# Row gather for the experts in plain fp32 from a resident normed activation, with the freed SBUF given to one more weight-piece slot in the prefetch ring

A Trainium2 kernel in raw Bass, reviewed for correctness before it was run.

## The reference

~~~python
import jax, jax.numpy as jnp
from jax import lax
import numpy as np
D_MODEL = 1024
BATCH = 1
SEQ = 256
DEPTH = 2
HEAD_DIM = 64
SB_HEADS = (3 * D_MODEL) // (8 * HEAD_DIM)
FOX_HEADS = (3 * D_MODEL) // (8 * HEAD_DIM)
SB_DIM = SB_HEADS * HEAD_DIM
FOX_DIM = FOX_HEADS * HEAD_DIM
POOL_WINDOWS = (2, 4, 8, 16)
POOL_DIM = D_MODEL // 4
POOL_GROUP = POOL_DIM // len(POOL_WINDOWS)
MIX_DIM = SB_DIM + FOX_DIM + POOL_DIM
SPLIT_POINTS = [SB_DIM, 2 * SB_DIM, 3 * SB_DIM,
                3 * SB_DIM + FOX_DIM, 3 * SB_DIM + 2 * FOX_DIM, 3 * SB_DIM + 3 * FOX_DIM,
                3 * SB_DIM + 3 * FOX_DIM + FOX_HEADS]
C_IN = 3 * SB_DIM + 3 * FOX_DIM + FOX_HEADS + POOL_DIM
Q_BLOCK = 128
MEM_LEN = 256
XA_HEADS = 4
XA_HEAD_DIM = D_MODEL // XA_HEADS
D_FF = ((8 * D_MODEL // 3 + 255) // 256) * 256
N_EXPERTS = 8
TOP_K = 2
MOE_BLOCK = 256
N_DENSE = (DEPTH + 1) // 2
N_MOE = DEPTH // 2
EPS = 1e-6
kernel_name = 'hymba_sb_fox_pool_moe_trunk'
def rmsnorm(x, g):
    xf = x.astype(jnp.float32)
    y = xf * lax.rsqrt(jnp.mean(xf * xf, axis=-1, keepdims=True) + EPS)
    return (y * g.astype(jnp.float32)).astype(x.dtype)
def _heads(t, n):
    b, s, _ = t.shape
    return t.reshape(b, s, n, HEAD_DIM).transpose(0, 2, 1, 3)
def _merge_blocks(o):
    nb, b, h, q, dh = o.shape
    return o.transpose(1, 0, 3, 2, 4).reshape(b, nb * q, h * dh)
def stick_breaking_attention(q, k, v):
    _, _, s_len, dh = q.shape
    scale = dh ** -0.5
    s_idx = jnp.arange(s_len)
    def block(i):
        t0 = i * Q_BLOCK
        qb = lax.dynamic_slice_in_dim(q, t0, Q_BLOCK, axis=2)
        z = jnp.einsum('bhqd,bhsd->bhqs', qb, k).astype(jnp.float32) * scale
        t_idx = t0 + jnp.arange(Q_BLOCK)
        mask = s_idx[None, :] < t_idx[:, None]
        log_beta = jax.nn.log_sigmoid(z)
        log_keep = jnp.where(mask, log_beta - z, 0.0)
        later = lax.cumsum(log_keep, axis=3, reverse=True) - log_keep
        w = jnp.where(mask, jnp.exp(log_beta + later), 0.0)
        return jnp.einsum('bhqs,bhsd->bhqd', w.astype(v.dtype), v)
    return _merge_blocks(lax.map(block, jnp.arange(s_len // Q_BLOCK)))
def forgetting_attention(q, k, v, log_f_cum):
    _, _, s_len, dh = q.shape
    scale = dh ** -0.5
    s_idx = jnp.arange(s_len)
    def block(i):
        t0 = i * Q_BLOCK
        qb = lax.dynamic_slice_in_dim(q, t0, Q_BLOCK, axis=2)
        cq = lax.dynamic_slice_in_dim(log_f_cum, t0, Q_BLOCK, axis=2)
        logits = (jnp.einsum('bhqd,bhsd->bhqs', qb, k).astype(jnp.float32) * scale
                  + cq[..., :, None] - log_f_cum[..., None, :])
        t_idx = t0 + jnp.arange(Q_BLOCK)
        mask = s_idx[None, :] <= t_idx[:, None]
        p = jax.nn.softmax(jnp.where(mask, logits, -jnp.inf), axis=-1)
        return jnp.einsum('bhqs,bhsd->bhqd', p.astype(v.dtype), v)
    return _merge_blocks(lax.map(block, jnp.arange(s_len // Q_BLOCK)))
def multiscale_pool(u, pool_w, pool_scale):
    _, s_len, _ = u.shape
    pos = jnp.arange(s_len)
    outs = []
    for g, win in enumerate(POOL_WINDOWS):
        ug = u[..., g * POOL_GROUP:(g + 1) * POOL_GROUP].astype(jnp.float32)
        cs = jnp.cumsum(ug, axis=1)
        cs_prev = jnp.pad(cs, ((0, 0), (win, 0), (0, 0)))[:, :s_len]
        count = jnp.minimum(pos + 1, win).astype(jnp.float32)[None, :, None]
        r = ((cs - cs_prev) / count - ug).astype(u.dtype)
        outs.append(r @ pool_w[g])
    return jnp.concatenate(outs, axis=-1) * pool_scale
def hybrid_mixer(hn, w_in, b_forget, pool_w, pool_scale, w_out):
    proj = hn @ w_in
    sq, sk, sv, fq, fk, fv, f_logit, u = jnp.split(proj, SPLIT_POINTS, axis=-1)
    sb = stick_breaking_attention(_heads(sq, SB_HEADS), _heads(sk, SB_HEADS), _heads(sv, SB_HEADS))
    log_f = jax.nn.log_sigmoid((f_logit + b_forget).astype(jnp.float32))
    log_f_cum = jnp.cumsum(log_f, axis=1).transpose(0, 2, 1)
    fox = forgetting_attention(_heads(fq, FOX_HEADS), _heads(fk, FOX_HEADS), _heads(fv, FOX_HEADS), log_f_cum)
    pool = multiscale_pool(u, pool_w, pool_scale)
    return jnp.concatenate([sb, fox, pool], axis=-1) @ w_out
def memory_cross_attention(hn, mn, wq, wkv, wo):
    b, s_len, _ = hn.shape
    m_len = mn.shape[1]
    q = (hn @ wq).reshape(b, s_len, XA_HEADS, XA_HEAD_DIM)
    k, v = jnp.split(mn @ wkv, 2, axis=-1)
    k = k.reshape(b, m_len, XA_HEADS, XA_HEAD_DIM)
    v = v.reshape(b, m_len, XA_HEADS, XA_HEAD_DIM)
    logits = jnp.einsum('bqhd,bmhd->bhqm', q, k).astype(jnp.float32) * (XA_HEAD_DIM ** -0.5)
    p = jax.nn.softmax(logits, axis=-1)
    o = jnp.einsum('bhqm,bmhd->bqhd', p.astype(v.dtype), v).reshape(b, s_len, D_MODEL)
    return o @ wo
def swiglu(h, w_gate, w_up, w_down):
    return (jax.nn.silu(h @ w_gate) * (h @ w_up)) @ w_down
def moe_swiglu(h, router_w, w_gate, w_up, w_down):
    b, s_len, d = h.shape
    xf = h.reshape(-1, d)
    n_tok = xf.shape[0]
    n_pairs = n_tok * TOP_K
    logits = (xf @ router_w).astype(jnp.float32)
    top_val, top_idx = lax.top_k(logits, TOP_K)
    gates = jax.nn.softmax(top_val, axis=-1)
    e_flat = top_idx.reshape(-1)
    tok_flat = jnp.repeat(jnp.arange(n_tok), TOP_K)
    g_flat = gates.reshape(-1)
    order = jnp.argsort(e_flat)
    e_s, tok_s, g_s = e_flat[order], tok_flat[order], g_flat[order]
    counts = jnp.bincount(e_flat, length=N_EXPERTS)
    padded = ((counts + MOE_BLOCK - 1) // MOE_BLOCK) * MOE_BLOCK
    start = jnp.cumsum(counts) - counts
    pend = jnp.cumsum(padded)
    pstart = pend - padded
    dest = pstart[e_s] + (jnp.arange(n_pairs) - start[e_s])
    n_blocks = -(-n_pairs // MOE_BLOCK) + N_EXPERTS
    n_rows = n_blocks * MOE_BLOCK
    buf_tok = jnp.zeros((n_rows,), jnp.int32).at[dest].set(tok_s.astype(jnp.int32))
    buf_g = jnp.zeros((n_rows,), jnp.float32).at[dest].set(g_s)
    blk_e = jnp.clip(jnp.searchsorted(pend, jnp.arange(n_blocks) * MOE_BLOCK, side='right'), 0, N_EXPERTS - 1)
    xs = xf[buf_tok].reshape(n_blocks, MOE_BLOCK, d)
    def expert_block(args):
        xb, e = args
        return swiglu(xb, w_gate[e], w_up[e], w_down[e])
    ys = lax.map(expert_block, (xs, blk_e)).reshape(n_rows, d)
    ys = ys * buf_g[:, None].astype(ys.dtype)
    out = jnp.zeros((n_tok, d), h.dtype).at[buf_tok].add(ys)
    return out.reshape(b, s_len, d)
def setup_inputs(seed: int = 0) -> dict:
    key = jax.random.key(seed)
    ks = jax.random.split(key, 26)
    f32 = jnp.float32
    def nrm(k, shape, fan_in):
        return jax.random.normal(k, shape, f32) * (fan_in ** -0.5)
    def gain(k, shape):
        return 1.0 + 0.05 * jax.random.normal(k, shape, f32)
    return {
        'x': jax.random.normal(ks[0], (BATCH, SEQ, D_MODEL), f32),
        'mem': jax.random.normal(ks[1], (BATCH, MEM_LEN, D_MODEL), f32),
        'mix_norm_pre': gain(ks[2], (DEPTH, D_MODEL)),
        'mix_norm_post': gain(ks[3], (DEPTH, D_MODEL)),
        'w_in': nrm(ks[4], (DEPTH, D_MODEL, C_IN), D_MODEL),
        'b_forget': 2.0 + 0.5 * jax.random.normal(ks[5], (DEPTH, FOX_HEADS), f32),
        'pool_w': nrm(ks[6], (DEPTH, len(POOL_WINDOWS), POOL_GROUP, POOL_GROUP), POOL_GROUP),
        'pool_scale': 1.0 + 0.1 * jax.random.normal(ks[7], (DEPTH, POOL_DIM), f32),
        'w_out': nrm(ks[8], (DEPTH, MIX_DIM, D_MODEL), MIX_DIM),
        'xa_norm_pre': gain(ks[9], (DEPTH, D_MODEL)),
        'xa_norm_post': gain(ks[10], (DEPTH, D_MODEL)),
        'mem_norm': gain(ks[11], (DEPTH, D_MODEL)),
        'xa_wq': nrm(ks[12], (DEPTH, D_MODEL, D_MODEL), D_MODEL),
        'xa_wkv': nrm(ks[13], (DEPTH, D_MODEL, 2 * D_MODEL), D_MODEL),
        'xa_wo': nrm(ks[14], (DEPTH, D_MODEL, D_MODEL), D_MODEL),
        'ffn_norm_pre': gain(ks[15], (DEPTH, D_MODEL)),
        'ffn_norm_post': gain(ks[16], (DEPTH, D_MODEL)),
        'dense_w_gate': nrm(ks[17], (N_DENSE, D_MODEL, D_FF), D_MODEL),
        'dense_w_up': nrm(ks[18], (N_DENSE, D_MODEL, D_FF), D_MODEL),
        'dense_w_down': nrm(ks[19], (N_DENSE, D_FF, D_MODEL), D_FF),
        'router_w': nrm(ks[20], (N_MOE, D_MODEL, N_EXPERTS), D_MODEL),
        'moe_w_gate': nrm(ks[21], (N_MOE, N_EXPERTS, D_MODEL, D_FF), D_MODEL),
        'moe_w_up': nrm(ks[22], (N_MOE, N_EXPERTS, D_MODEL, D_FF), D_MODEL),
        'moe_w_down': nrm(ks[23], (N_MOE, N_EXPERTS, D_FF, D_MODEL), D_FF),
    }
def reference(x, mem, mix_norm_pre, mix_norm_post, w_in, b_forget, pool_w, pool_scale, w_out,
              xa_norm_pre, xa_norm_post, mem_norm, xa_wq, xa_wkv, xa_wo,
              ffn_norm_pre, ffn_norm_post, dense_w_gate, dense_w_up, dense_w_down,
              router_w, moe_w_gate, moe_w_up, moe_w_down):
    h = x
    for i in range(DEPTH):
        a = hybrid_mixer(rmsnorm(h, mix_norm_pre[i]), w_in[i], b_forget[i], pool_w[i], pool_scale[i], w_out[i])
        h = h + rmsnorm(a, mix_norm_post[i])
        c = memory_cross_attention(rmsnorm(h, xa_norm_pre[i]), rmsnorm(mem, mem_norm[i]),
                                   xa_wq[i], xa_wkv[i], xa_wo[i])
        h = h + rmsnorm(c, xa_norm_post[i])
        hn = rmsnorm(h, ffn_norm_pre[i])
        j = i // 2
        if i % 2 == 0:
            f = swiglu(hn, dense_w_gate[j], dense_w_up[j], dense_w_down[j])
        else:
            f = moe_swiglu(hn, router_w[j], moe_w_gate[j], moe_w_up[j], moe_w_down[j])
        h = h + rmsnorm(f, ffn_norm_post[i])
    return h
_drawn_inputs = setup_inputs
def setup_inputs(seed=0):
    import zlib
    import numpy as np
    out = dict(_drawn_inputs(seed))
    spreads = {}
    factors = {}
    for name, (base, spread) in spreads.items():
        noise = np.random.default_rng([zlib.crc32(name.encode()), seed]).standard_normal(out[name].shape)
        drawn = base * np.exp(spread * noise) if base else spread * noise
        out[name] = __import__('jax').numpy.asarray(drawn.astype(out[name].dtype))
    for name, factor in factors.items():
        out[name] = (out[name] * factor).astype(out[name].dtype)
    return out
~~~

## The kernel before

This version passed the check below.

Parts that the change does not touch are left out, as marked.

~~~python
from contextlib import ExitStack, nullcontext
import numpy as np
import concourse.bass as bass
from concourse import mybir
ALU = mybir.AluOpType
ACT = mybir.ActivationFunctionType
AX_X = mybir.AxisListType.X
F32 = mybir.dt.float32
F32R = mybir.dt.float32r
I32 = mybir.dt.int32
U32 = mybir.dt.uint32
P = 128
D = 1024
SEQ = 256
DEPTH = 2
KT = D // P
TT = SEQ // P
HD = 64
HEADS = 6
MIX = HEADS * HD
PAIRS = HEADS // 2
XH = 4
XHD = D // XH
FF = 2816
FFC = 256
STEPS = FF // FFC
FPS = FFC // P
EXPERTS = 8
WINDOWS = (2, 4, 8, 16)
PAD = WINDOWS[-1]
SMALL_DMAS = 2 + DEPTH * len(WINDOWS)
HALF = 512
BANKS = 8
LOW = -1.0e30
TRI = P + SEQ
RAW = 6
SPLIT = 3
ADDED = 2 * SPLIT + 4
PIECE = KT * FFC
PIECE_DMAS = 1
NORMS = 7
PIECES = 30
MIXER = 3 * STEPS
HALF_BLOCK = P // 2
QUARTER = P // 4
HALVES = 4
HALF_PIECE = PIECE // 2
WIDE = 2 * FFC
WIDE_STEPS = 6
GROUPS = 4
UNITS = ((1, 0, 6), (0, 0, 3), (3, 0, 6), (0, 3, 6), (2, 0, 6), (6, 0, 6), (5, 0, 3), (4, 0, 6), (5, 3, 6), (7, 0, 6))
COUNT_UNITS = len(UNITS)
STEPS_BEFORE = [sum(stop - start for _, start, stop in UNITS[:u]) for u in range(COUNT_UNITS + 1)]
STRAIGHT_OF = (3, 1, 1, 0, 0, 3, 1, 0)
STRAIGHT = {u: STRAIGHT_OF[expert] for u, (expert, _, _) in enumerate(UNITS)}
WIDE_SLOTS = {3: P + P // 4, 4: SEQ}
MOST = {0: QUARTER, 1: HALF_BLOCK, 2: P, **WIDE_SLOTS}
AT_START, BEHIND_TURN, BEHIND_XO, BEHIND_DENSE, BEHIND_LOGITS = 12, 16, 26, 42, 8
ROW_PAIRS = KT // 2
FIRST_BY_ACT, FIRST_BY_DVE = (0, 2), (1, 3)
STAGES = [("mixT", 4), ("u", 2), ("f", 1), ("fqk", 6), ("sqk", 6), ("pool", 2), ("v", 6), ("out", 8),
          ("memT", 4), ("xk", 8), ("xv", 8), ("xaT", 4), ("xq", 8), ("xo", 8), ("ffT", 4)]
COUNT = dict(STAGES)
TURNED_BEFORE = {("out", 6): "memT", ("xv", 2): "xaT"}
ORDER = [(name, i) for name, count in STAGES if name not in TURNED_BEFORE.values() for i in range(count)]
# ... lines 66 to 68 left out
SPLIT_STAGES = ("mixT", "pool", "memT", "xaT", "ffT")
MIXED_IN_ORDER = [k for k in range(KT) if k % PAIRS < PAIRS - 1 or k >= 2 * PAIRS] + [PAIRS - 1, 2 * PAIRS - 1]
PIECE_STAGES = ("u", "fqk", "sqk", "v", "out", "xk", "xv", "xq", "xo")
PIECE_TILES = [(name, i) for name in PIECE_STAGES for i in range(0, COUNT[name], 2)]
assert len(PIECE_TILES) == PIECES
PER_LAYER = len(ORDER)
NORMED = ("out", "xo")
# ... lines 76 to 82 left out
MOVER = movers()
C_IDENT, C_EPS, C_FIRST = 0, 128, 132
C_IOTA, C_KEPT = 132, 388
C_TRI, C_NEG, C_ONES = 388, 516, 644
C_STRICT, C_MIN, C_CAUSAL = 900, 1284, 1668
C_INV, C_END = 2052, 2564
G_MIX, G_XA, G_MEM, G_FF, G_POOL, G_ROWS = 0, 16, 32, 48, 64, 68
GAIN_OF = {"mixT": G_MIX, "xaT": G_XA, "memT": G_MEM, "ffT": G_FF}
C_MOE = (DEPTH - 1) * (PIECES + MIXER) + PIECES
TOTAL = C_MOE + MIXER * EXPERTS
def of_step(s):
    return 2 if s < WIDE_STEPS - 1 else 1
def in_stream():
    order = []
    for u, (_, start, stop) in enumerate(UNITS):
        for s in range(start, stop):
            for kind in ("gate", "up"):
# ... lines 100 to 104 left out
STREAM = in_stream()
PLACE_OF = {what: C_MOE + n for n, what in enumerate(STREAM)}
PIECES_BEFORE = [sum(what[0] < u for what in STREAM) for u in range(COUNT_UNITS + 1)]
# ... lines 108 to 112 left out
ROWS_AT = {WIDE_STEPS: {(1, "up"): 0, (2, "up"): 1, (3, "up"): 2, (4, "up"): 3, (5, "up"): "spread"},
# ... lines 114 to 118 left out
def lay_out(given):
# ... lines 120 to 123 left out
    for layer in range(DEPTH):
        w_in, w_kv = given["w_in"][layer], given["xa_wkv"][layer]
        of_stage = {"u": w_in[:, pool:], "fqk": w_in[:, fox:fox + 2 * MIX], "sqk": w_in[:, 0:2 * MIX],
                    "out": given["w_out"][layer], "xk": w_kv[:, 0:D], "xv": w_kv[:, D:],
                    "xq": given["xa_wq"][layer], "xo": given["xa_wo"][layer]}
        sb, forgetting = w_in[:, 2 * MIX:3 * MIX], w_in[:, 5 * MIX:6 * MIX]
        of_stage["v"] = np.concatenate([sb, forgetting], axis=1)
        for p, (stage, i) in enumerate(PIECE_TILES):
            put(layer * (PIECES + MIXER) + p, of_stage[stage][:, i // 2 * FFC:(i // 2 + 1) * FFC])
    for n in range(STEPS):
        at = slice(n * FFC, (n + 1) * FFC)
        for j, name in enumerate(("dense_w_gate", "dense_w_up")):
            put(PIECES + (3 * n - 1 if n else 0) + j, given[name][0][:, at])
        put(PIECES + (3 * n + 4 if n < STEPS - 1 else MIXER - 1), given["dense_w_down"][0][at])
    for u, (e, start, stop) in enumerate(UNITS):
        for s in range(start, stop):
            n = of_step(s)
# ... lines 141 to 153 left out
def constants():
# ... lines 155 to 165 left out
    c[:, C_IOTA:C_IOTA + SEQ] = np.arange(SEQ)
    for g, w in enumerate(WINDOWS):
        col = C_INV + SEQ * (g // 2)
        c[64 * (g % 2):64 * (g % 2) + 64, col:col + SEQ] = 1.0 / np.minimum(np.arange(SEQ) + 1, w)
    c[:, C_EPS] = 1e-6
    return c
def build(nc, a, out, consts_dram):
    with ExitStack() as ctx:
        def sb(name, shape, dt=F32):
            return ctx.enter_context(nc.sbuf_tensor(name, shape, dt))
        def sem(name):
            return ctx.enter_context(nc.semaphore(name))
        banks = ctx.enter_context(nc.psum_tensor("banks", [P, BANKS, HALF], F32))
        with ExitStack() as as_low:
            raw_low = as_low.enter_context(nc.sbuf_tensor("raw_low", [P, RAW, PIECE], F32R))
        raw = sb("raw", [P, RAW, PIECE])
        res = sb("res", [P, TT, D])
        cst = sb("cst", [P, C_KEPT])
        gcols = sb("gcols", [P, G_ROWS])
        stats = sb("stats", [P, 3, 2 * NORMS * DEPTH])
        small = sb("small", [P, 328])
        count_i = sb("count_i", [P, EXPERTS], I32)
        topi = sb("topi", [P, TT, 8], U32)
        with ExitStack() as before_experts:
            w_high = before_experts.enter_context(nc.sbuf_tensor("w_high", [P, SPLIT, PIECE], F32R))
            w_low = before_experts.enter_context(nc.sbuf_tensor("w_low", [P, SPLIT, PIECE], F32R))
            rows = before_experts.enter_context(nc.sbuf_tensor("rows", [P, 2, 2 * KT * SEQ], F32R))
            hT = before_experts.enter_context(nc.sbuf_tensor("hT", [P, 2 * FPS, SEQ], F32R))
            xn = before_experts.enter_context(nc.sbuf_tensor("xn", [P, TT, D], F32))
            phase = before_experts.enter_context(nc.sbuf_tensor("phase", [P, 9 * D], F32))
            early = before_experts.enter_context(nc.sbuf_tensor("early", [P, C_END - C_KEPT], F32))
            poolw = before_experts.enter_context(nc.sbuf_tensor("poolw", [P, DEPTH, 2, P], F32))
            w_forget = before_experts.enter_context(nc.sbuf_tensor("w_forget", [P, DEPTH, KT, HEADS], F32))
            h_res = before_experts.enter_context(nc.sbuf_tensor("h_res", [P, TT, D], F32))
        hT_high, hT_low = hT[:, 0:FPS, :], hT[:, FPS:2 * FPS, :]
        f_high, f_low = (hT[:, i, 0:KT * HEADS].rearrange("p (k h) -> p k h", k=KT) for i in range(2))
        with ExitStack() as as_low:
            added_low = as_low.enter_context(nc.sbuf_tensor("added_low", [P, ADDED, PIECE], F32R))
        added = sb("added", [P, ADDED, PIECE])
        with ExitStack() as as_parts:
            turned_parts = as_parts.enter_context(nc.sbuf_tensor("turned_parts", [P, 2, GROUPS, P], F32R))
        turned = sb("turned", [P, GROUPS, SEQ])
        xn_low = sb("xn_low", [P, TT, D], F32R)
        xn_high = sb("xn_high", [P, TT, D], F32R)
        place = sb("place", [P, TT, SEQ], F32R)
        strict_one, every_one = place[:, 0, 0:P], place[:, 0, P:2 * P]
        chosen_one = place[:, 1, 0:TT * 8].rearrange("p (t e) -> p t e", t=TT)
        with ExitStack() as in_dense:
            hT_end = in_dense.enter_context(nc.sbuf_tensor("hT_end", [P, 2 * FPS, SEQ], F32R))
        inner_odd = sb("inner_odd", [P, WIDE])
        after_heads = sb("after_heads", [P, 4096])
        with ExitStack() as as_low:
            rows_low = as_low.enter_context(nc.sbuf_tensor("rows_low", [P, 2, KT, SEQ], F32R))
        token_rows = sb("token_rows", [P, 2, KT, SEQ])
        rows_high = sb("rows_high", [P, KT, P], F32R)
        piece_high = sb("piece_high", [P, HALVES, HALF_PIECE], F32R)
        kept = nc.dram_tensor("kept", (SEQ, D), F32, kind="Internal").ap()
        ident = cst[:, C_IDENT:C_IDENT + P]
        neg_tri = early[:, C_TRI - C_KEPT:C_TRI + P - C_KEPT]
        neg_ones = early[:, C_NEG - C_KEPT:C_NEG + P - C_KEPT]
        ones = early[:, C_ONES - C_KEPT:C_ONES + SEQ - C_KEPT]
        strict = early[:, C_STRICT - C_KEPT:C_STRICT + TRI - C_KEPT]
        low_min = early[:, C_MIN - C_KEPT:C_MIN + TRI - C_KEPT]
        causal = early[:, C_CAUSAL - C_KEPT:C_CAUSAL + TRI - C_KEPT]
        iota = cst[:, C_IOTA:C_IOTA + SEQ]
# ... lines 231 to 235 left out
        def view(t, at, *dims):
# ... lines 237 to 242 left out
            return flat.rearrange("p (a b c) -> p a b c", a=dims[0], b=dims[1])
        def plain(t):
            return t.bitcast(F32)
        (x_high, x_low), (mix_high, mix_low) = (
            [view(rows[:, i, :], j * KT * SEQ, KT, SEQ) for j in range(2)] for i in range(2))
        x_high_f, x_low_f = plain(x_high), plain(x_low)
        qkT = view(phase, 0, 12, SEQ)
        vals = view(phase, 3072, TT, 2 * MIX)
# ... lines 251 to 273 left out
        gpost = phase[:, 8192:9216]
        flat_xn = xn[:, :, :].rearrange("p t d -> p (t d)")
        fox_q = view(flat_xn, 0, HEADS, SEQ)
        fox_k = view(phase, 0, HEADS, SEQ)
# ... lines 278 to 308 left out
        up_to_quarter = view(small, 80, 8)
        consts_in = sem("consts_in")
        ident_in = sem("ident_in")
        x_in = [sem(f"x_in{t}") for t in range(TT)]
        mem_in = sem("mem_in")
        vectors_in = sem("vectors_in")
        forget_in = sem("forget_in")
        small_in = sem("small_in")
        gpost_in = sem("gpost_in")
        raw_in = [sem(f"raw_in{s}") for s in range(RAW + ADDED)]
        h_kept, h_back = sem("h_kept"), sem("h_back")
        high_ready = sem("high_ready")
        low_ready = sem("low_ready")
        act_step = sem("act_step")
        dve_step = sem("dve_step")
        pool_step = sem("pool_step")
        tile_full = sem("tile_full")
        tile_high = sem("tile_high")
        tile_act = sem("tile_act")
# ... lines 328 to 345 left out
        xa_scored, xa_max, xa_exp, xa_prob, xa_turned, xa_pt, xa_out, xa_high, xa_mix = (
            sem(f"xa_{n}") for n in ("scored", "max", "exp", "prob", "turned", "pt", "out", "high", "mix"))
        mixed = sem("mixed")
        silu_ready = sem("silu_ready")
        gate_summed, up_summed = sem("gate_summed"), sem("up_summed")
        hidden_ready = sem("hidden_ready")
        hidden_turned = sem("hidden_turned")
        hT_half, hT_ready = sem("hT_half"), sem("hT_ready")
        gpre_in, router_ready = sem("gpre_in"), sem("router_ready")
        row_gained, row_high, row_low = sem("row_gained"), sem("row_high"), sem("row_low")
        x_by_dve = sem("x_by_dve")
        rest_silu, rest_hidden, rest_turned, rest_ready = (
            sem(f"rest_{n}") for n in ("silu", "hidden", "turned", "ready"))
        rest_done, half_done = sem("rest_done"), sem("half_done")
        half_high, half_low = sem("half_high"), sem("half_low")
        rows_high_ready, rows_low_ready = sem("rows_high_ready"), sem("rows_low_ready")
        turned_high = sem("turned_high")
        y_first, y_second = sem("y_first"), sem("y_second")
        logits_full = sem("logits_full")
# ... lines 365 to 376 left out
        def wait_moved(eng, n):
            for who, moved in enumerate((tile_act, tile_dve)):
                count = MOVER[:n].count(who)
                if count:
# ... lines 381 to 388 left out
        def wait_used(eng, layer, c, r):
            start = first_piece(layer)
            p = c - start - SPLIT
            if p < 0:
                if layer:
# ... lines 394 to 398 left out
            if p >= PIECES or not isinstance(r, int) or r:
                eng.wait_ge(mixed, r * RAW + (c - SPLIT - before_mixer(layer) + 1))
        def weights(at, *dims):
            return view(w_high[:, at, :], 0, *dims), view(w_low[:, at, :], 0, *dims)
# ... lines 403 to 468 left out
        def experts(eng, name, do):
            for e in range(COUNT_UNITS):
# ... lines 471 to 477 left out
                else:
                    eng.br_cond(tokens < MOST[here - 1] + 1, f"{name}_under{here}_{e}", f"{name}_at{here}_{e}")
                    with nc.body(f"{name}_at{here}_{e}", valid_engines=[eng.engine]):
                        eng.br_cond(tokens < MOST[here] + 1, f"{name}_class{here}_{e}", f"{name}_over{here}_{e}")
                with nc.body(f"{name}_class{here}_{e}", valid_engines=[eng.engine]):
                    do(e, here)
                    eng.br(f"{name}_next{e}")
                nc.switch_bb(f"{name}_next{e}")
        def other_classes(eng, name, do):
            for e in range(COUNT_UNITS):
                tokens, here, before = counts[name][e], STRAIGHT.get(e, 1), chosen_in[name][e]
                def choose(label, classes):
                    with nc.body(f"{name}_{label}_{e}", parent=before, valid_engines=[eng.engine]):
                        if len(classes) == 1:
                            eng.br(f"{name}_class{classes[0]}_{e}")
# ... lines 493 to 499 left out
                for groups in range(0, GROUPS + 1):
                    if groups != here:
                        with nc.body(f"{name}_class{groups}_{e}", parent=before, valid_engines=[eng.engine]):
                            back = eng.mark_branch_hint_location()
                            back = do(e, groups) or back
# ... lines 505 to 511 left out
        def head_bank(layer, b):
            return banks[:, (tile(layer, "pool") + b) % BANKS, :]
        def cross_bank(layer, b):
            return banks[:, (tile(layer, "xq") + b) % BANKS, :]
        def halves_of_output(dst, blocks):
            if blocks == 1:
                return [(dst[:, 0, j * HALF:(j + 1) * HALF], banks[:, j, :]) for j in range(2)]
            return [(dst[:, j, :], banks[:, 2 * j:2 * j + 2, :].rearrange("p a b -> p (a b)")) for j in range(2)]
        more_from = c_moe + RAW
        ring = [RAW + (2 * SPLIT + i) % ADDED for i in range(ADDED)] + [(more_from + i) % RAW for i in range(RAW)]
        def high_at(c):
            return w_high[:, c % SPLIT, :]
        def low_at(c):
            return w_low[:, c % SPLIT, :]
        def slot(c):
            return c % RAW if c < more_from else ring[(c - more_from) % len(ring)]
        def raw_at(c):
            return raw[:, slot(c), :] if slot(c) < RAW else added[:, slot(c) - RAW, :]
        def raw_low_at(c):
            return raw_low[:, slot(c), :] if slot(c) < RAW else added_low[:, slot(c) - RAW, :]
        def half_number(c, half):
            return 2 * (c - c_moe) + half
        def halves(e, kind, s):
            return [(piece(e, kind, s, i), half) for i in range(of_step(s)) for half in range(2)]
        def high_half(c, half):
            return piece_high[:, half_number(c, half) % HALVES, :]
        def low_half(c, half):
            return raw_low_at(c)[:, half * HALF_PIECE:(half + 1) * HALF_PIECE]
        def raw_half(c, half):
# ... lines 541 to 543 left out
        def wait_loaded(eng, c, r=0):
            loads = r + c // RAW + 1
            if c >= more_from:
                loads = (c - more_from) // len(ring) + 1 + len(range(slot(c), more_from, RAW) if slot(c) < RAW else ())
            eng.wait_ge(raw_in[slot(c)], loads * (16 * PIECE_DMAS))
        counts = {}
        chosen_in = {name: [] for name in ("act", "dve", "pe")}
        block = ctx.enter_context(nc.Block())
        @block.sync
        def _(sp):
# ... lines 554 to 561 left out
                    sp.wait_ge(h_ready, TT * (3 * layer + q))
                name = ("mix_norm_post", "xa_norm_post", "ffn_norm_post")[q]
                dst = gpost if (layer, q) != (DEPTH - 1, 2) else gpost_last
                sp.dma_start(dst, a[name][layer:layer + 1, :].to_broadcast([P, D])).then_inc(gpost_in, 16)
            def keep_h():
                for t in range(TT):
                    sp.wait_ge(h_ready, TT * (3 * DEPTH - 2) + TT)
                    sp.dma_start(kept[t * P:(t + 1) * P, :], h_res[:, t, :]).then_inc(h_kept, 16)
            def load(c, r=0, n=None):
                if c == more_from:
                    sp.wait_ge(tile_full, after(DEPTH - 1, "xv"))
                if c == more_from + 2:
                    keep_h()
                    sp.wait_ge(tile_full, after(DEPTH - 1, "xo"))
                if c >= more_from + ADDED:
                    wait_mixed(sp, c - len(ring))
                elif RAW <= c < more_from:
                    sp.wait_ge(low_ready, r * RAW + (c - RAW + 1))
                src = a["pieces"][bass.ds(n + c, 1), :, :].rearrange("o p n -> p (o n)") if n is not None else a["pieces"][c]
                sp.dma_start(raw_at(c), src).then_inc(raw_in[slot(c)], 16)
            def mixer(c):
                load(c)
                load(c + 1)
                with sp.Fori(0, (STEPS - 1) // 2) as n:
                    for j in range(6):
                        load(c + 2 + j, n, n * 6)
                load(c + MIXER - 1)
            for layer in range(DEPTH):
                for p in range(PIECES):
                    if (layer, p) == (0, SPLIT):
                        sp.dma_start(cst[:, C_FIRST:C_KEPT], consts_dram[:, C_FIRST:C_KEPT]).then_inc(consts_in, 16)
                        sp.dma_start(early[:, :], consts_dram[:, C_KEPT:C_END]).then_inc(consts_in, 16)
# ... lines 594 to 605 left out
                if layer == DEPTH - 1:
                    wait_mixed(sp, TOTAL + 1 - len(ring))
                load_gpost(layer, 2)
            sp.wait_ge(h_kept, TT * 16)
# ... lines 610 to 688 left out
        def _(act):
# ... lines 690 to 812 left out
            def take_hidden(c, r, n, first=False, last=False):
# ... lines 814 to 817 left out
                if not first:
                    act.wait_ge(mixed, r * RAW + (c + 3 - before_mixer(0)))
                move(hT_high, hidden).then_inc(hT_half, 1)
            def silu(n):
# ... lines 822 to 845 left out
            def dense(layer, c):
# ... lines 847 to 853 left out
                square_output(layer, c + MIXER - 1)
            def take_rows(e, pair, bank):
                act.wait_ge(gathered, ROW_PAIRS * e + pair + 1)
                both = token_rows[:, e % 2, 2 * pair:2 * pair + 2, :].rearrange("p a b -> p (a b)")
                move(both, banks[:, bank, :]).then_inc(x_ready, 1)
            def expert(e, groups):
                blocks, bank = blocks_of(groups), rows_bank(groups)
# ... lines 861 to 872 left out
                def take_spread():
                    act.wait_ge(spread_full, e + 1)
                    move(spread[:, 0:blocks, :].rearrange("p a b -> p (a b)"),
                         banks[:, bank, 0:blocks * SEQ]).then_inc(spread_ready, 1)
                start, stop = UNITS[e][1:]
                last = stop - 1
# ... lines 879 to 952 left out
            for layer in range(DEPTH):
# ... lines 954 to 959 left out
                if layer:
                    split(layer - 1, first_piece(layer) - 1 + SPLIT)
                if layer == 0:
                    act.wait_ge(forget_in, 16)
                move(f_high, w_forget[:, layer, :, :]).then_inc(forget_high, 1)
                if layer == 0:
                    for c in range(1, SPLIT):
                        split(0, c)
                take_all(layer, "u")
# ... lines 969 to 1000 left out
                take_all(layer, "xo", last_split=False)
                pre(layer, 2)
                take_all(layer, "ffT")
                if layer == 0:
                    split_behind(layer, "xo")
                c = first_piece(layer) + PIECES
                if layer == 0:
                    dense(0, c)
                else:
                    for t in range(TT):
                        act.wait_ge(row_gained, t + 1)
                        move(xn_high[:, t, :], xn[:, t, :]).then_inc(row_high, 1)
                    act.wait_ge(gap_ready, 1)
                    act.activation(egap[:, :], gap[:, :], ACT.Exp).then_inc(gap_exp, 1)
                    act.wait_ge(rank_ready, 1)
                    counts["act"] = [count_of(act, 0)]
                    for pair in FIRST_BY_ACT:
                        take_rows(0, pair, pair)
                    act.wait_ge(h_kept, TT * 16)
                    experts(act, "act", expert)
                    act.preload_act_table_set("natural_log_exp_and_others")
# ... lines 1022 to 1032 left out
        def _(dve):
# ... lines 1034 to 1043 left out
            def pre(layer, q):
                for t in range(TT):
                    normed(norm(layer, 2 * q), t, xn, h_res).then_inc(xn_ready, 1)
            def give_gain(dst, src, at, post=gpost):
                return dve.tensor_tensor(dst, src, post[:, at], ALU.mult)
# ... lines 1049 to 1051 left out
            def move(out_, in_, scale=1.0):
                return dve.tensor_scalar(out_, in_, scale, None, ALU.mult)
            def low(out_, in_, high, gain=None):
                if gain is None:
                    return dve.tensor_tensor(out_, in_, plain(high), ALU.subtract)
                return dve.scalar_tensor_tensor(out=out_, in0=in_, scalar=gain, in1=plain(high), op0=ALU.mult,
                                                op1=ALU.subtract)
            def split(layer, c, r=0):
                dve.wait_ge(high_ready, r * RAW + (c + 1))
                low(low_at(c), raw_at(c), high_at(c)).then_inc(low_ready, 1)
            def take(layer, stage, i):
                n = tile(layer, stage, i)
                if splits(layer, stage):
                    dve.wait_ge(tile_high, highs_before(n) + 1)
                    for high, src, gain, dst in split_tile(layer, stage, i):
                        ins = low(dst, src, high, gain)
                    ins.then_inc(tile_dve, 1)
                elif stage in NORMED:
# ... lines 1070 to 1131 left out
            def heads(layer):
                for i in range(1, HEADS + 2):
# ... lines 1134 to 1142 left out
                    if i >= 2 and i % 2 == 1:
                        pair = (i - 3) // 2
                        dve.wait_ge(sb_high, PAIRS * layer + pair + 1)
                        low(mix_low[:, pair, :], head_bank(layer, 7)[:, 0:SEQ], mix_high[:, pair, :]).then_inc(sb_mix, 1)
                        dve.wait_ge(fox_high, PAIRS * layer + pair + 1)
                        low(mix_low[:, PAIRS + pair, :], head_bank(layer, 6)[:, 0:SEQ],
# ... lines 1149 to 1171 left out
            def sum_parts(half, c, r, dst, done):
                dve.wait_ge(mixed, r * RAW + (c + 1 + half - before_mixer(0)))
                dve.tensor_reduce(dst, both_parts(half), AX_X, ALU.add).then_inc(done, 1)
            def product(n):
# ... lines 1176 to 1178 left out
            def take_hidden(n, last=False):
                dve.wait_ge(hT_half, n + 1)
                high, dst = hT_last if last else (hT_high, hT_low)
                low(dst, hidden, high).then_inc(hT_ready, 1)
            def step(layer, c, r, n, ahead=(0, 1, 2), last=False):
                def split_next(i):
# ... lines 1185 to 1234 left out
            def expert(e, groups):
# ... lines 1236 to 1284 left out
                def make_low(c, half):
                    dve.wait_ge(half_high, half_number(c, half) + 1)
                    if half == 0:
                        dve.wait_ge(rest_done, c - c_moe + 1)
                    low(low_half(c, half), raw_half(c, half), high_half(c, half)).then_inc(half_low, 1)
                def split_expert():
                    dve.wait_ge(rows_high_ready, e + 1)
                    low(rows_low[:, e % 2, :, 0:P], token_rows[:, e % 2, :, 0:P], rows_high[:, :, :]).then_inc(rows_low_ready, 1)
                    for c, half in halves(e, "gate", start):
                        make_low(c, half)
# ... lines 1295 to 1338 left out
                        take_turned(s)
                if groups < GROUPS:
                    take_turned(last)
                take_output()
            def route_rows():
                dve.wait_ge(gpre_in, 16)
                dve.wait_ge(tile_full, after(DEPTH - 1, "ffT"))
                for t in range(TT):
                    dve.tensor_tensor(xn[:, t, :], xn[:, t, :], gpre, ALU.mult).then_inc(row_gained, 1)
                for t in range(TT):
                    dve.wait_ge(row_high, t + 1)
                    low(xn_low[:, t, :], xn[:, t, :], xn_high[:, t, :]).then_inc(row_low, 1)
                move(strict_one, strict[:, 0:P])
                chain(move(every_one, ones[:, 0:P]))
            def route():
                dve.wait_ge(logits_full, 1)
                chain(dve.tensor_copy(logits.rearrange("p a b -> p (a b)"), banks[:, 7, 0:TT * 8]))
                for t in range(TT):
                    ins = dve.max(top[:, t, :], logits[:, t, :])
                chain(ins)
                for t in range(TT):
# ... lines 1360 to 1401 left out
            for layer in range(DEPTH):
# ... lines 1403 to 1409 left out
                dve.wait_ge(forget_high, layer + 1)
                low(f_low, w_forget[:, layer, :, :], f_high).then_inc(forget_low, 1)
                if layer == 0:
                    for c in range(1, SPLIT):
# ... lines 1414 to 1479 left out
        def _(pe):
            def bank(n):
                if n >= BANKS:
                    m = n - BANKS
# ... lines 1484 to 1539 left out
            def head_front(layer, i):
# ... lines 1541 to 1544 left out
                pe.matmul(b[:, SEQ:TRI], sk[:, P:SEQ], sq[:, P:SEQ], start=False, stop=False,
                          skip_group_check=True).then_inc(sb_scored, 1)
                b = head_bank(layer, i % 2)
                if i >= 2:
# ... lines 1549 to 1553 left out
            def heads(layer):
                for i in range(1, HEADS + 2):
                    if 2 <= i < HEADS:
                        head_front(layer, i)
                    if i <= HEADS:
# ... lines 1559 to 1564 left out
                        pe.matmul(b[:, SEQ:TRI], neg_tri, keep[:, SEQ:TRI], start=False, stop=True,
                                  skip_group_check=True).then_inc(sb_summed, 1)
                        pe.wait_ge(fox_prob, n + 1)
                        if j >= 1:
# ... lines 1569 to 1575 left out
                    if i >= 2:
                        j, n = i - 2, HEADS * layer + i - 2
                        out_rows, pairs = own_rows(j), PAIRS * layer + j // 2
                        for kind, b, wt, ready, moved, done in ((0, 7, sb_w, sb_wt, sb_mix, sb_out),
# ... lines 1580 to 1586 left out
                            pe.matmul(o[:, P:SEQ], v1, wt[:, j % 2, SEQ:TRI], start=False, stop=True,
                                      skip_group_check=True).then_inc(done, 1)
            def cross_front(layer, i):
                n = XH * layer + i
# ... lines 1591 to 1630 left out
            def gate_or_up(c, at, half, turned=None, before=None):
# ... lines 1632 to 1635 left out
                for j in range(FPS):
                    dst, cols = banks[:, 4 + 2 * half + j, :], slice(j * P, (j + 1) * P)
                    for k in range(KT):
                        if turned is not None and j == 0:
                            wait_turned(turned, "ffT", k)
                        pe.matmul(dst.rearrange("p (h s) -> p h s", h=2), w_h[:, k, cols], x_both[:, k, :, :],
                                  start=(k == 0), stop=False, skip_group_check=True)
                        ins = pe.matmul(dst[:, 0:SEQ], w_l[:, k, cols], x_high[:, k, :], start=False, stop=(k == KT - 1),
                                        skip_group_check=True)
                ins.then_inc(mixed, 1)
            def down(c, at, n, begin=False, halves=False):
# ... lines 1647 to 1657 left out
                        ins.then_inc(y_half, 1)
                ins.then_inc(mixed, 1)
            def step(c, at, n, begin=False):
                gate_or_up(c, at, 0, before=n)
                gate_or_up(c + 1, (at + 1) % SPLIT, 1, before=n)
                down(c + 2, (at + 2) % SPLIT, n - 1, begin)
            def gather(e, pair, bank):
                pe.wait_ge(place_ready, TT * (e + 1))
                for d in (2 * pair, 2 * pair + 1):
                    for h, part in enumerate((xn_high, xn_low)):
                        for t in range(TT):
                            ins = pe.matmul(banks[:, bank, d % 2 * SEQ:(d % 2 + 1) * SEQ], part[:, t, d * P:(d + 1) * P],
                                            place[:, t, :], start=(h == 0 and t == 0), stop=(h == 1 and t == TT - 1),
                                            skip_group_check=True)
                ins.then_inc(gathered, 1)
            def share(e, halves):
                pe.wait_ge(spread_ready, e + 1)
                pe.wait_ge(y_first, e + 1)
                pe.wait_ge(y_second, e + 1)
                def add(blocks):
                    for i in halves:
                        t, hh = i // 2, i % 2
                        for m in range(blocks):
                            ins = pe.matmul(banks[:, i, :], spread[:, m, t * P:(t + 1) * P],
                                            y_sb[:, m, hh * HALF:(hh + 1) * HALF], start=(m == 0), stop=(m == blocks - 1))
                        ins.then_inc(sum_full, 1)
                with pe.If(counts["pe"][e] < P + 1):
                    add(1)
                with pe.Else():
                    add(2)
            def expert(e, groups):
                blocks, bank = blocks_of(groups), rows_bank(groups)
                x = token_rows[:, e % 2, :, :]
                start, stop = UNITS[e][1:]
# ... lines 1692 to 1698 left out
                def plain_product(dst, stay, move, start, stop):
                    return pe.matmul(dst, stay, move, start=start, stop=stop, skip_group_check=True)
                def columns(half, s):
                    kind, dst = ("gate", "up")[half], banks[:, 4 + half, :]
# ... lines 1703 to 1965 left out
            for layer in range(DEPTH):
# ... lines 1967 to 1982 left out
                for c in range(COUNT["pool"]):
                    pe.matmul(bank(tile(layer, "pool", c))[:, 0:SEQ], poolw[:, layer, c, :], pool_r[:, c, :],
                              start=True, stop=True).then_inc(tile_full, 1)
                pieces(layer, "v", x_parts, of=range(4))
# ... lines 1987 to 2002 left out
                pieces(layer, "xo", mix_parts)
                keep_busy(bank(tile(layer, "ffT")), BEHIND_XO)
                turn_stage(layer, "ffT", xn, xn_ready, TT * (3 * layer + 3))
                c = first_piece(layer) + PIECES
                if layer == 0:
                    gate_or_up(c, 0, 0, turned=0)
                    gate_or_up(c + 1, 1, 1)
                    step(c + 2, 2, 1, begin=True)
                    with pe.Fori(0, STEPS - 2) as i:
                        step(i * 3 + (c + 5), 2, i + 2)
                    down(c + MIXER - 1, 2, STEPS - 1, halves=True)
# ... lines 2014 to 2024 left out
                ins.then_inc(logits_full, 1)
                keep_busy(banks[:, 5, :], BEHIND_LOGITS)
                pe.wait_ge(chosen_ready, 1)
                for at, mask, which in ((0, strict_one, slice(0, TT)), (8, every_one, slice(0, 1)),
                                        (16, every_one, slice(0, 1)), (16, every_one, slice(1, TT))):
                    ins = pe.matmul(banks[:, 6, at:at + 8 * (which.stop - which.start)], mask,
                                    chosen_one[:, which, :].rearrange("p t e -> p (t e)"), start=(at == 0),
                                    stop=(which.stop == TT and at > 0), skip_group_check=True)
                ins.then_inc(rank_full, 1)
                pe.wait_ge(row_high, TT)
                pe.wait_ge(row_low, TT)
                pe.wait_ge(rank_ready, 1)
                counts["pe"] = [count_of(pe, 0)]
                for pair in range(ROW_PAIRS):
                    gather(0, pair, pair)
                experts(pe, "pe", expert)
                leave = pe.mark_branch_hint_location()
                share(COUNT_UNITS - 1, range(4))
            pe.br("pe_done").branch_hint(leave)
            other_classes(pe, "pe", expert)
_INS = ["x", "mem", "mix_norm_post", "pool_w", "xa_norm_post", "ffn_norm_pre", "ffn_norm_post"]
def kernel(**inputs):
    import concourse.bacc as bacc
    from concourse.bass_utils import run_bass_kernel_spmd
    nc = bacc.Bacc("TRN2", target_bir_lowering=False, num_devices=1, dynamic_dma_scratch_size=8192)
    arrays, aps = {}, {}
    given = {name: np.asarray(arr) for name, arr in inputs.items()}
    for name, arr in {**{name: given[name] for name in _INS}, **lay_out(given)}.items():
        arr = np.ascontiguousarray(arr)
        arrays[f"in_{name}_dram"] = arr
        aps[name] = nc.dram_tensor(f"in_{name}_dram", arr.shape, mybir.dt.from_np(arr.dtype), kind="ExternalInput").ap()
    table = constants()
    arrays["in_constants_dram"] = table
    consts = nc.dram_tensor("in_constants_dram", table.shape, F32, kind="ExternalInput").ap()
    out = nc.dram_tensor("out_0_dram", (1, SEQ, D), F32, kind="ExternalOutput").ap()
# ... lines 2060 to 2063 left out
~~~

## The change

The expert gather used a high/low float32r pair of the normed rows, `xn_high` and `xn_low`, costing 16 KiB per partition and extra ACT and DVE work before the first gather. The change keeps `xn` resident and multiplies it by the one-hot `place` in plain fp32, so both copies, their splits and two semaphores go away. The space saved holds a further weight slot, `more`, at the head of the expert ring. Its load need not wait for the rows and weight buffers that the `added` slots overlay, so the first piece beyond `raw` is fetched earlier.

~~~diff
--- before.py
+++ after.py
@@ -35,8 +35,9 @@
 TRI = P + SEQ
 RAW = 6
 SPLIT = 3
 ADDED = 2 * SPLIT + 4
+MORE = 1
 PIECE = KT * FFC
 PIECE_DMAS = 1
 NORMS = 7
 PIECES = 30
@@ -179,8 +180,9 @@
         with ExitStack() as as_low:
             raw_low = as_low.enter_context(nc.sbuf_tensor("raw_low", [P, RAW, PIECE], F32R))
         raw = sb("raw", [P, RAW, PIECE])
         res = sb("res", [P, TT, D])
+        xn = sb("xn", [P, TT, D])
         cst = sb("cst", [P, C_KEPT])
         gcols = sb("gcols", [P, G_ROWS])
         stats = sb("stats", [P, 3, 2 * NORMS * DEPTH])
         small = sb("small", [P, 328])
@@ -190,9 +192,8 @@
             w_high = before_experts.enter_context(nc.sbuf_tensor("w_high", [P, SPLIT, PIECE], F32R))
             w_low = before_experts.enter_context(nc.sbuf_tensor("w_low", [P, SPLIT, PIECE], F32R))
             rows = before_experts.enter_context(nc.sbuf_tensor("rows", [P, 2, 2 * KT * SEQ], F32R))
             hT = before_experts.enter_context(nc.sbuf_tensor("hT", [P, 2 * FPS, SEQ], F32R))
-            xn = before_experts.enter_context(nc.sbuf_tensor("xn", [P, TT, D], F32))
             phase = before_experts.enter_context(nc.sbuf_tensor("phase", [P, 9 * D], F32))
             early = before_experts.enter_context(nc.sbuf_tensor("early", [P, C_END - C_KEPT], F32))
             poolw = before_experts.enter_context(nc.sbuf_tensor("poolw", [P, DEPTH, 2, P], F32))
             w_forget = before_experts.enter_context(nc.sbuf_tensor("w_forget", [P, DEPTH, KT, HEADS], F32))
@@ -204,10 +205,8 @@
         added = sb("added", [P, ADDED, PIECE])
         with ExitStack() as as_parts:
             turned_parts = as_parts.enter_context(nc.sbuf_tensor("turned_parts", [P, 2, GROUPS, P], F32R))
         turned = sb("turned", [P, GROUPS, SEQ])
-        xn_low = sb("xn_low", [P, TT, D], F32R)
-        xn_high = sb("xn_high", [P, TT, D], F32R)
         place = sb("place", [P, TT, SEQ], F32R)
         strict_one, every_one = place[:, 0, 0:P], place[:, 0, P:2 * P]
         chosen_one = place[:, 1, 0:TT * 8].rearrange("p (t e) -> p t e", t=TT)
         with ExitStack() as in_dense:
@@ -217,8 +216,11 @@
         with ExitStack() as as_low:
             rows_low = as_low.enter_context(nc.sbuf_tensor("rows_low", [P, 2, KT, SEQ], F32R))
         token_rows = sb("token_rows", [P, 2, KT, SEQ])
         rows_high = sb("rows_high", [P, KT, P], F32R)
+        with ExitStack() as as_low:
+            more_low = as_low.enter_context(nc.sbuf_tensor("more_low", [P, MORE, PIECE], F32R))
+        more = sb("more", [P, MORE, PIECE])
         piece_high = sb("piece_high", [P, HALVES, HALF_PIECE], F32R)
         kept = nc.dram_tensor("kept", (SEQ, D), F32, kind="Internal").ap()
         ident = cst[:, C_IDENT:C_IDENT + P]
         neg_tri = early[:, C_TRI - C_KEPT:C_TRI + P - C_KEPT]
@@ -314,9 +316,9 @@
         vectors_in = sem("vectors_in")
         forget_in = sem("forget_in")
         small_in = sem("small_in")
         gpost_in = sem("gpost_in")
-        raw_in = [sem(f"raw_in{s}") for s in range(RAW + ADDED)]
+        raw_in = [sem(f"raw_in{s}") for s in range(RAW + ADDED + MORE)]
         h_kept, h_back = sem("h_kept"), sem("h_back")
         high_ready = sem("high_ready")
         low_ready = sem("low_ready")
         act_step = sem("act_step")
@@ -351,9 +353,9 @@
         hidden_ready = sem("hidden_ready")
         hidden_turned = sem("hidden_turned")
         hT_half, hT_ready = sem("hT_half"), sem("hT_ready")
         gpre_in, router_ready = sem("gpre_in"), sem("router_ready")
-        row_gained, row_high, row_low = sem("row_gained"), sem("row_high"), sem("row_low")
+        row_gained = sem("row_gained")
         x_by_dve = sem("x_by_dve")
         rest_silu, rest_hidden, rest_turned, rest_ready = (
             sem(f"rest_{n}") for n in ("silu", "hidden", "turned", "ready"))
         rest_done, half_done = sem("rest_done"), sem("half_done")
@@ -517,18 +519,22 @@
             if blocks == 1:
                 return [(dst[:, 0, j * HALF:(j + 1) * HALF], banks[:, j, :]) for j in range(2)]
             return [(dst[:, j, :], banks[:, 2 * j:2 * j + 2, :].rearrange("p a b -> p (a b)")) for j in range(2)]
         more_from = c_moe + RAW
-        ring = [RAW + (2 * SPLIT + i) % ADDED for i in range(ADDED)] + [(more_from + i) % RAW for i in range(RAW)]
+        ring = [RAW + ADDED + i for i in range(MORE)] + [RAW + (2 * SPLIT + i) % ADDED for i in range(ADDED)] + [(more_from + i) % RAW for i in range(RAW)]
         def high_at(c):
             return w_high[:, c % SPLIT, :]
         def low_at(c):
             return w_low[:, c % SPLIT, :]
         def slot(c):
             return c % RAW if c < more_from else ring[(c - more_from) % len(ring)]
         def raw_at(c):
+            if slot(c) >= RAW + ADDED:
+                return more[:, slot(c) - RAW - ADDED, :]
             return raw[:, slot(c), :] if slot(c) < RAW else added[:, slot(c) - RAW, :]
         def raw_low_at(c):
+            if slot(c) >= RAW + ADDED:
+                return more_low[:, slot(c) - RAW - ADDED, :]
             return raw_low[:, slot(c), :] if slot(c) < RAW else added_low[:, slot(c) - RAW, :]
         def half_number(c, half):
             return 2 * (c - c_moe) + half
         def halves(e, kind, s):
@@ -567,14 +573,14 @@
                 for t in range(TT):
                     sp.wait_ge(h_ready, TT * (3 * DEPTH - 2) + TT)
                     sp.dma_start(kept[t * P:(t + 1) * P, :], h_res[:, t, :]).then_inc(h_kept, 16)
             def load(c, r=0, n=None):
-                if c == more_from:
+                if c == more_from + MORE:
                     sp.wait_ge(tile_full, after(DEPTH - 1, "xv"))
-                if c == more_from + 2:
+                if c == more_from + MORE + 2:
                     keep_h()
                     sp.wait_ge(tile_full, after(DEPTH - 1, "xo"))
-                if c >= more_from + ADDED:
+                if c >= more_from + ADDED + MORE:
                     wait_mixed(sp, c - len(ring))
                 elif RAW <= c < more_from:
                     sp.wait_ge(low_ready, r * RAW + (c - RAW + 1))
                 src = a["pieces"][bass.ds(n + c, 1), :, :].rearrange("o p n -> p (o n)") if n is not None else a["pieces"][c]
@@ -1006,11 +1012,8 @@
                 c = first_piece(layer) + PIECES
                 if layer == 0:
                     dense(0, c)
                 else:
-                    for t in range(TT):
-                        act.wait_ge(row_gained, t + 1)
-                        move(xn_high[:, t, :], xn[:, t, :]).then_inc(row_high, 1)
                     act.wait_ge(gap_ready, 1)
                     act.activation(egap[:, :], gap[:, :], ACT.Exp).then_inc(gap_exp, 1)
                     act.wait_ge(rank_ready, 1)
                     counts["act"] = [count_of(act, 0)]
@@ -1344,11 +1347,8 @@
                 dve.wait_ge(gpre_in, 16)
                 dve.wait_ge(tile_full, after(DEPTH - 1, "ffT"))
                 for t in range(TT):
                     dve.tensor_tensor(xn[:, t, :], xn[:, t, :], gpre, ALU.mult).then_inc(row_gained, 1)
-                for t in range(TT):
-                    dve.wait_ge(row_high, t + 1)
-                    low(xn_low[:, t, :], xn[:, t, :], xn_high[:, t, :]).then_inc(row_low, 1)
                 move(strict_one, strict[:, 0:P])
                 chain(move(every_one, ones[:, 0:P]))
             def route():
                 dve.wait_ge(logits_full, 1)
@@ -1663,13 +1663,11 @@
                 down(c + 2, (at + 2) % SPLIT, n - 1, begin)
             def gather(e, pair, bank):
                 pe.wait_ge(place_ready, TT * (e + 1))
                 for d in (2 * pair, 2 * pair + 1):
-                    for h, part in enumerate((xn_high, xn_low)):
-                        for t in range(TT):
-                            ins = pe.matmul(banks[:, bank, d % 2 * SEQ:(d % 2 + 1) * SEQ], part[:, t, d * P:(d + 1) * P],
-                                            place[:, t, :], start=(h == 0 and t == 0), stop=(h == 1 and t == TT - 1),
-                                            skip_group_check=True)
+                    for t in range(TT):
+                        ins = pe.matmul(banks[:, bank, d % 2 * SEQ:(d % 2 + 1) * SEQ], xn[:, t, d * P:(d + 1) * P],
+                                        plain(place[:, t, :]), start=(t == 0), stop=(t == TT - 1), skip_group_check=True)
                 ins.then_inc(gathered, 1)
             def share(e, halves):
                 pe.wait_ge(spread_ready, e + 1)
                 pe.wait_ge(y_first, e + 1)
@@ -2030,10 +2028,9 @@
                     ins = pe.matmul(banks[:, 6, at:at + 8 * (which.stop - which.start)], mask,
                                     chosen_one[:, which, :].rearrange("p t e -> p (t e)"), start=(at == 0),
                                     stop=(which.stop == TT and at > 0), skip_group_check=True)
                 ins.then_inc(rank_full, 1)
-                pe.wait_ge(row_high, TT)
-                pe.wait_ge(row_low, TT)
+                pe.wait_ge(row_gained, TT)
                 pe.wait_ge(rank_ready, 1)
                 counts["pe"] = [count_of(pe, 0)]
                 for pair in range(ROW_PAIRS):
                     gather(0, pair, pair)
~~~

## The check

The check is the build for the chip, then a run in the instruction-level simulator with its race detector on. The run must end, and the outputs must be finite and agree with the reference within bounds. The ways it can end:

A. it passes
B. a data race: two accesses to the same memory (SBUF, PSUM or DRAM) that nothing orders, a PSUM bank conflict among them
C. a semaphore race: a wait that different increments can meet, or an increment or clear that is not ordered with a wait and can change what the wait sees
D. deadlock or hang: instructions wait on each other for ever, whether the build finds the cycle, the simulator stops, or the run times out
E. NaN or inf turns up in an output or on the way
F. wrong values: finite, but they differ from the reference by more than the check allows
G. a read of memory that was never written or still holds another tile's data, or an access out of bounds
H. the build refuses the kernel: no space, an operand or instruction that the hardware rules do not allow, or a check of the builder such as low-precision accumulation
I. the chip stops the program with an error

## The review, before the run

**SBUF budget.** Two 8 KiB tensors leave the overlay. `xn` moves to the resident part (+8 KiB) and `more` is added (+8 KiB). The top stays at about 220,656 bytes of the 221,184 left after the 8 KiB DMA scratch, so it still fits.

**Overlay map (highest risk).** Tensors opened under `before_experts` are released, and later ones reuse the same bytes. Offsets below count from the start of that region in the new version.
- Old tenants: `w_high` and `w_low` 0–49152, `rows` to 81920, `hT` to 86016, `phase` to 122880, `early` to 131584, `poolw` to 133632, `w_forget` to 134016, `h_res` 134016–142208.
- New tenants: `added` to 81920, `turned` to 86016, `place` to 88064, `inner_odd` to 90112, `after_heads` to 106496, `token_rows` to 122880, `rows_high` to 126976, `more` 126976–135168, `piece_high` to 151552.

So `more` covers the tail of `early`, all of `poolw` and `w_forget`, and bytes 134016–135168 of `h_res`. That last part is 1152 bytes, `h_res[:, 0, 0:288]` on every partition.

**Who orders the load into `more`.** `ring[0]` is now slot 16, so `load(more_from)` writes `more`. In `load`, the xv wait moved to `c == more_from + MORE`. The xo wait and `keep_h()` moved to `more_from + MORE + 2`. Neither the `wait_mixed` branch nor `RAW <= c < more_from` applies, so this load has no wait of its own.

It inherits only earlier SP waits. With `c_moe` = 93, `load(98)` waits for `low_ready >= 93`, meaning piece 92, the last xo piece, has been split. PE needs that split before it can finish xo. The wait can therefore be met before the cross-attention residual is added. Any `load_gpost(1, 1)` ahead of it asks only for `h_ready >= 8`.

`h_res` is live then. The residual update must produce its final value (`h_ready` 10), DVE reads it in `normed(..., xn, h_res)`, and `keep_h` copies it to `kept`. `keep_h` comes later on the same SP queue, but queue order does not order two DMAs, as the Trainium skill's DMA page says. No wait on `raw_in[16]` stands between them. The DMA write into `more` thus races with DVE accesses and with the `kept` DMA's read.

The old version was safe: `rows_high` and `piece_high` overlay `h_res`, but ACT writes them after `act.wait_ge(h_kept, TT * 16)`. The new DMA has no such guard. Without a detector, weights could replace residual values.

**Other parts under `more`.** It starts 4096 bytes into `early`, past `ones` and `strict[:, 0:P]`, which `route_rows` still reads. The masks, `poolw` and `w_forget` are finished with by layer 1's xo.

**Gather.** PE waits for `row_gained >= TT`, two increments from the in-place DVE multiply. That multiply follows the ffT transposes through `tile_full`. Per unit, `place_ready` is unchanged. Both operands are fp32, `start` is at t=0 and `stop` at t=1, and a one-hot product loses nothing. No shown line still waits for `row_high` or `row_low`.

**Ring arithmetic.** The length is 17 and `raw_in` has 17 entries. From `more_from + 11` the raw slots return, and `c - 17` is `c_moe + i`, the same residue mod 6, so the waited piece owns the slot. `wait_loaded` counts agree. `added[6]` still waits for xv and `added[8]` for xo.

**Shifted overlays.** `place`, `after_heads` and `token_rows` move lower in `phase`. The shown writes follow ffT or rank; the timing of loads into `after_heads` is not visible, a smaller doubt.

The least trust goes to the unguarded load into `more`.

A 4%, B 86%, C 1%, D 1%, E 1%, F 4%, G 2%, H 1%, I 0%.

Forecast: B.

## The result

The version failed with a data race.

~~~text
RaceCondition: Single-core race (core 0)
READ(h_res) without proper synchronization with prior op WRITE(more) that updates raw_in16 to 16, but this READ only waited on raw_in16 >= 0. The prior op is SDMA packets on HWDGE queue of SP (qSPDynamicHW) engines 0,1,2,3,4,5,6,7,8,9,10,11,12,13,14,15 (#111 on engine 0).
Prior Instruction I-270 :  SP DMACopy out=[dt.float32@more_set:[[2048, 128], [1, 2048]]] in=[dt.float32@in_pieces_dram_set+25952256:[[2048, 128], [1, 2048]]] queue=qSPDynamicHW mode=Copy oob_is_err=True cce_op=AluOpType.bypass single_packet=False ant_dge_precooked=True  update:S[raw_in16]+=16
Current Instruction I-5992 : DVE TensorScalarPtr wait:S[rms_ready]>=23 out=[dt.float32@h_res_set:[[2048, 128], [1, 1024]]] in=[dt.float32@res_set:[[2048, 128], [1, 1024]], dt.float32@stats_set+78:[[84, 128], [1, 1]], dt.float32@h_res_set:[[2048, 128], [1, 1024]]] op0=AluOpType.mult reverse0=False op1=AluOpType.add reverse1=False apply_transpose=False is_tensor_scalar_addr=False is_scalar_tensor_tensor=True is_tensor_tensor_scan=False negate_second_output=False  update:S[h_ready]++1
~~~

## The repair

A later version passed the same check. Against the failing version:

~~~diff
--- before.py
+++ after.py
@@ -211,22 +211,22 @@
         chosen_one = place[:, 1, 0:TT * 8].rearrange("p (t e) -> p t e", t=TT)
         with ExitStack() as in_dense:
             hT_end = in_dense.enter_context(nc.sbuf_tensor("hT_end", [P, 2 * FPS, SEQ], F32R))
         inner_odd = sb("inner_odd", [P, WIDE])
         after_heads = sb("after_heads", [P, 4096])
         with ExitStack() as as_low:
             rows_low = as_low.enter_context(nc.sbuf_tensor("rows_low", [P, 2, KT, SEQ], F32R))
         token_rows = sb("token_rows", [P, 2, KT, SEQ])
         rows_high = sb("rows_high", [P, KT, P], F32R)
+        piece_high = sb("piece_high", [P, HALVES, HALF_PIECE], F32R)
         with ExitStack() as as_low:
             more_low = as_low.enter_context(nc.sbuf_tensor("more_low", [P, MORE, PIECE], F32R))
         more = sb("more", [P, MORE, PIECE])
-        piece_high = sb("piece_high", [P, HALVES, HALF_PIECE], F32R)
         kept = nc.dram_tensor("kept", (SEQ, D), F32, kind="Internal").ap()
         ident = cst[:, C_IDENT:C_IDENT + P]
         neg_tri = early[:, C_TRI - C_KEPT:C_TRI + P - C_KEPT]
         neg_ones = early[:, C_NEG - C_KEPT:C_NEG + P - C_KEPT]
         ones = early[:, C_ONES - C_KEPT:C_ONES + SEQ - C_KEPT]
         strict = early[:, C_STRICT - C_KEPT:C_STRICT + TRI - C_KEPT]
         low_min = early[:, C_MIN - C_KEPT:C_MIN + TRI - C_KEPT]
         causal = early[:, C_CAUSAL - C_KEPT:C_CAUSAL + TRI - C_KEPT]
         iota = cst[:, C_IOTA:C_IOTA + SEQ]
~~~

## Which parts matter

Each of these was run through the same check:

- only the part of the repair at lines 220 to 220 (from `with ExitStack() as as_low:`) of the failing version: was refused by the build ("ValueError: Tensor name 'piece_high' already used (TensorDebugInfo(tensor_name='piece_high', format='NHC', shape=VecI64([128, 4, 1024]))) /   line 2058, in kernel: build(nc, aps, out, consts) /   line 224, in build: piece_high = sb("piece_high", [P, HALVES, HALF_PIECE], F32R)")

## Why

The fault is where `more` lies, together with a load that has no wait covering that place.

**The overlap.** Tensors opened under `before_experts` are released, and later tensors reuse their bytes. Counting from the start of that region, the early tenants end with `h_res` at 134016–142208. The later ones, up to `more`, are:
- `added` to 81920 and `turned` to 86016;
- `place` to 88064 and `inner_odd` to 90112;
- `after_heads` to 106496, `token_rows` to 122880 and `rows_high` to 126976;
- `more` at 126976–135168.

So 1152 bytes of `more`, on every partition, are `h_res[:, 0, 0:288]`.

**The missing order.** `ring` now begins with `RAW + ADDED`, so piece `more_from` goes to slot 16, which is `more`. The first explicit condition moved to `if c == more_from + MORE:`. The call `load(more_from)` therefore has only what earlier SP instructions waited for. With `c_moe` = 93, `load(98)` waited for `low_ready` >= 93. The last xo piece is then split, which does not mean that the xo product has been added to the residual.

**The message.** The DMA reads from offset 25952256. A piece is 128 × 2048 = 262144 elements, so this is piece 99, which is `more_from`. It writes `more` and increments `raw_in16`. The DVE instruction reads `res` and `h_res`, writes `h_res` and increments `h_ready`, so it is a residual update. It names `h_res` without an offset, which is t = 0, the row whose first 288 values `more` covers. The wait on the instruction itself is for `rms_ready`. DVE had not waited on `raw_in16` at all, and SP had not waited for this update. Nothing orders the two.

The statistics offset 78 is 2 × 28 + 22, the 23rd column of the third plane. Together with the SP wait above, it fits the cross-attention residual of the last layer. The `norm` function is left out, so that identification is inferred.

**The repair.** It moves `piece_high` in front of `more`. Now `piece_high` takes 126976–143360 and `more` takes 143360–151552. Since `h_res` ends at 142208, `more` shares no byte with any tensor under `before_experts`. The load then needs no wait against them, and the early prefetch stays. `more_low` moves with it and keeps the same address as `more`, which `raw_low_at` relies on. The total size is unchanged.

This is a cure: the shared bytes are gone. `piece_high` now covers all of `h_res`, as it covered most of it in the version before the change. ACT reaches its expert code only after `act.wait_ge(h_kept, TT * 16)`. The lines that write `piece_high` are left out, but the repaired version passed.

The repair's two changed lines are one move, and neither is idle. Adding the declaration at line 220 alone was refused because the name `piece_high` was already used. That run is only a duplicate name and says nothing about the race.

**Not settled.** The tool reports one pair. The DMA overlaps by address with the `kept` copy and with the later DVE reads in `normed` as well, but whether the checker would have flagged those was not run. Curing it with waits before `load(more_from)` instead would have to cover the residual update, the DVE reads in `normed` and the `kept` copy, which SP issues only at `more_from + MORE + 2`; that would cost the early load and was not run.

## On a chip

Yes, it could do harm on a chip: the weight load can land before the residual update reads the row, so that the update adds to weights and then overwrites part of the loaded piece, or after the update has written it and before a later reader, so that up to 288 residual values per partition are replaced by weights. In both cases the numbers can go wrong. This rests on the overlap worked out from the code and on the Trainium skill's DMA page, by which a DMA's data is known to have landed once its full completion increment has arrived, and any wait for other work happens on the issuing sequencer before dispatch; no run on hardware is shown.

## The review in hindsight

The review named the cause and the letter. Two steps decided it. The first was the address count: `more` covers "bytes 134016–135168 of `h_res`". The second was reading `load` for `c == more_from` and finding that "this load has no wait of its own", then asking what `load(98)` guarantees.

The tool's message agrees with both: piece 99 into `more`, against a DVE access to `h_res` that never waited on `raw_in16`. The review listed the residual update, the DVE read in `normed` and the `kept` copy as parties without choosing among them; the tool named the update. That is no real flaw.

Its statement that ACT writes `rows_high` and `piece_high` rests on lines that are partly left out. The forecast did not depend on it.

## What to carry to other kernels

When tensors overlay released ones, recompute the byte ranges of all of them after any tensor is added, removed or moved, and list which old tenants each new one covers. When a ring gains a slot at its head, check which waits moved to a later index, and ask what still orders the first load into the new slot. A buffer that is to be loaded early belongs where no live tensor lies; here swapping two declarations gave that without a new wait.
